# A change to a kernel

A Trainium2 kernel in raw Bass. Each change is traced through the code before it is run; then its result is given, and at the end why.

## The inputs

From the reference program:

~~~python
D_MODEL = 1024
BATCH = 1
SEQ = 256
DEPTH = 2
DEC_BATCH = 8
DEC_SEQ = 4
PAST_LEN = 2048
PAGE_SIZE = 128
CHUNK = 128
A_GROUPS = 8
A_GROUP_DIM = 128
D_A = A_GROUPS * A_GROUP_DIM
D_B = D_MODEL
CONV_W = 31
N_MEM = 256
M_HEADS = 4
M_HEAD_DIM = 256
D_M = M_HEADS * M_HEAD_DIM
PEER_HEADS = 8
PEER_KEY_DIM = 128
PEER_HALF = PEER_KEY_DIM // 2
N_KEYS = 128
N_EXPERTS = N_KEYS * N_KEYS
PEER_TOPK = 16
PEER_BLOCK = 256
EPS = 1e-6
SPLITS = [D_A, 2 * D_A, 2 * D_A + D_B, 2 * D_A + 2 * D_B, 2 * D_A + 2 * D_B + D_M,
          2 * D_A + 2 * D_B + D_M + D_MODEL, 2 * D_A + 2 * D_B + D_M + 2 * D_MODEL]
D_IN = 2 * D_A + 2 * D_B + D_M + 3 * D_MODEL
kernel_name = 'hybrid_sgu_conformer_peer_decoder_step'
_drawn_inputs = setup_inputs
def setup_inputs(seed: int = 0) -> dict:
    key = jax.random.key(seed)
    ks = iter(jax.random.split(key, 40))
    f32 = jnp.float32
    def nrm(shape, scale):
        return jax.random.normal(next(ks), shape, f32) * scale
    def gain(shape):
        return 1.0 + 0.05 * jax.random.normal(next(ks), shape, f32)
    return {
        'x_prompt': nrm((BATCH, SEQ, D_MODEL), 1.0),
        'x_sample': nrm((DEC_BATCH, DEC_SEQ, D_MODEL), 1.0),
        'mem_prompt': nrm((BATCH, N_MEM, D_MODEL), 1.0),
        'cache_mem_k': nrm((DEPTH, DEC_BATCH, N_MEM, M_HEADS, M_HEAD_DIM), 1.0),
        'cache_mem_v': nrm((DEPTH, DEC_BATCH, N_MEM, M_HEADS, M_HEAD_DIM), 1.0),
        'state_conv': nrm((DEPTH, DEC_BATCH, CONV_W - 1, D_B), 0.5),
        'norm_mix_g': gain((DEPTH, D_MODEL)),
        'w_in': nrm((DEPTH, D_MODEL, D_IN), D_MODEL ** -0.5),
        'a_ln_g': gain((DEPTH, D_A)),
        'a_ln_b': nrm((DEPTH, D_A), 0.02),
        'a_ws': nrm((DEPTH, A_GROUPS, CHUNK, CHUNK), 0.5 * CHUNK ** -0.5),
        'a_bs': gain((DEPTH, A_GROUPS, CHUNK)),
        'b_conv_w': nrm((DEPTH, CONV_W, D_B), CONV_W ** -0.5),
        'b_conv_b': nrm((DEPTH, D_B), 0.02),
        'b_ln_g': gain((DEPTH, D_B)),
        'b_ln_b': nrm((DEPTH, D_B), 0.02),
        'mem_norm_g': gain((DEPTH, D_MODEL)),
        'w_mem_k': nrm((DEPTH, D_MODEL, D_M), D_MODEL ** -0.5),
        'w_mem_v': nrm((DEPTH, D_MODEL, D_M), D_MODEL ** -0.5),
        'w_o_a': nrm((DEPTH, D_A, D_MODEL), D_A ** -0.5),
        'w_o_b': nrm((DEPTH, D_B, D_MODEL), D_B ** -0.5),
        'w_o_m': nrm((DEPTH, D_M, D_MODEL), D_M ** -0.5),
        'w_out': nrm((DEPTH, D_MODEL, D_MODEL), 0.5 * D_MODEL ** -0.5),
        'norm_ffn_g': gain((DEPTH, D_MODEL)),
        'peer_wq': nrm((DEPTH, D_MODEL, PEER_HEADS * PEER_KEY_DIM), D_MODEL ** -0.5),
        'peer_keys': nrm((DEPTH, PEER_HEADS, 2, N_KEYS, PEER_HALF), PEER_HALF ** -0.5),
        'peer_u': nrm((DEPTH, N_EXPERTS, D_MODEL), D_MODEL ** -0.5),
        'peer_v': nrm((DEPTH, N_EXPERTS, D_MODEL), (PEER_HEADS * PEER_TOPK) ** -0.5),
        'final_norm_g': gain((D_MODEL,)),
    }
def setup_inputs(seed=0):
    import zlib
    import numpy as np
    out = dict(_drawn_inputs(seed))
    spreads = {}
    factors = {'a_ln_b': 2.787,
     'a_bs': 4.172,
     'b_conv_b': 4.812,
     'b_ln_g': 3.731,
     'b_ln_b': 8.0,
     'norm_ffn_g': 3.812}
    for name, (base, spread) in spreads.items():
        noise = np.random.default_rng([zlib.crc32(name.encode()), seed]).standard_normal(out[name].shape)
        drawn = base * np.exp(spread * noise) if base else spread * noise
        out[name] = __import__('jax').numpy.asarray(drawn.astype(out[name].dtype))
    for name, factor in factors.items():
        out[name] = (out[name] * factor).astype(out[name].dtype)
    return out
~~~

## The kernel

This version passes the check below. Parts that the changes do not touch are left out, as marked.

~~~python
from contextlib import ExitStack
import numpy as np
import concourse.bass as bass
from concourse import mybir
F32 = mybir.dt.float32
U32 = mybir.dt.uint32
ALU = mybir.AluOpType
ACT = mybir.ActivationFunctionType
AX = mybir.AxisListType
P = 128
DEPTH = 2
D = 1024
KB = D // P
T_S = 32
NSEQ, DSEQ = 8, 4
TILES = 3
CONV_W = 31
PAST = CONV_W - 1
# ... lines 19 to 21 left out
PH, NK, TOPK = 8, 128, 16
NEXP = NK * NK
NEG = -3.0e38
PORTIONS = 2 * DEPTH
# ... lines 26 to 28 left out
STEPS = (8, 10)
FIRST = [sum(STEPS[i % 2] for i in range(m)) for m in range(PORTIONS + 1)]
NSTEP = FIRST[PORTIONS]
PAIRS = 8
SLOTS = 5
SCORE_SLOTS = 10
GROUP = []
# ... lines 36 to 47 left out
EARLY = [(1, "glu", i) for i in range(4)]
KEPT = [("va", 3)]
ITEMS = [it for m in range(PORTIONS) for it in items(m) if it not in EARLY and it[1] != "keys" and it[1:] not in KEPT]
ITEM = {it: n for n, it in enumerate(ITEMS)}
RING = 4
WKIND = [("glu", 8), ("mk", 4), ("mv", 4), ("q", 4), ("va", 4), ("ua", 4), ("mg", 24), ("mw", 24), ("out", 4), ("wq", 4)]
GATE, OWN = (0, 4, 8, 10, 16, 18), (2, 6, 12, 14, 20, 22)
WROW = {}
for _k, _c in WKIND:
    for _i in range(_c):
        WROW[_k, _i] = len(WROW)
NW = len(WROW)
PER = dict(
# ... lines 61 to 69 left out
    pe_mg=(24, 0), pe_proj=(0, 24), gsig=(6, 24), mg=(6, 24), pe_mt=(2, 0), mt=(2, 0), pe_out=(4, 4), xo=(4, 4),
# ... lines 71 to 77 stand in the diff
def freed(m, kind, i):
# ... lines 79 to 82 left out
def parts(p):
    h, across = (3.6, 4.4)[p], (3.5, 4.8)[p]
    kv = 6.9
    def some(name, cost, *numbers):
        return [(f"{name}{i}", cost) for i in numbers]
    def S(i):
        return some("S", 1.2, i)
    def T(i):
        return some("T", 0.8, i)
    def O(i):
        return some("O", 1.2, i)
# ... lines 94 to 101 stand in the diff
        out += O(0) + T(1) + S(3) + some("va", across, 1) + O(1) + T(2) + some("va", across, 2) + O(2) + T(3)
# ... lines 103 to 135 left out
    kind, i = last.rstrip("0123456789"), int(last[len(last.rstrip("0123456789")):])
# ... lines 137 to 154 left out
def build(nc, x_in, consts_in, mem_in, cache_in, state_in, w_in, small_in, vecs_in, fing_in, ws_in, wss_in,
          keys_in, uv_in, y_out, memk_out, memv_out, convp_out, convs_out, vn_out):
    with ExitStack() as ctx:
        def sb(name, shape, dt=F32):
            return ctx.enter_context(nc.sbuf_tensor(name, shape, dt))
        def sem(name):
            return ctx.enter_context(nc.semaphore(name))
        S = {name: sem("s_" + name) for name in tuple(PER) + RUN}
        w_landed = [sem(f"w_landed{i}") for i in range(RING)]
        uv_landed = [sem(f"uv_landed{i}") for i in range(SLOTS)]
# ... lines 165 to 174 stand in the diff
        spread_landed = sem("spread_landed")
# ... lines 176 to 181 stand in the diff
        ring = [ring_region[:, 2 * D * i:2 * D * (i + 1)] for i in range(RING)]
# ... lines 183 to 189 left out
        iota16 = consts[:, 2 * P + 32:2 * P + 48]
        small = sb("small", [P, KB * CONV_W + 6 * KB])
        wconv = small[:, 0:KB * CONV_W].rearrange("p (c w) -> p c w", c=KB)
        g_mix, g_mem, conv_b, bln_g, bln_b, g_ffn = (small[:, KB * (CONV_W + i):KB * (CONV_W + i + 1)] for i in range(6))
        vecs = sb("vecs", [P, P])
# ... lines 195 to 200 left out
        xnT, yMA, yB, merged = feature("xnT"), feature("yMA"), feature("yB"), feature("merged")
# ... lines 202 to 236 left out
        scores = sb("scores", [P, SCORE_SLOTS, 256])
        pick = sb("pick", [P, 512 + 244])
        cand, rest, onehot = pick[:, 0:256], pick[:, 256:512], pick[:, 0:512]
# ... lines 240 to 243 left out
        top_v, top_if, cand_v, ab_f = cut(32), cut(32), cut(16), cut(32)
        pick_k = ab_f
        eid_f, gexp, gate, hid, gel = cut(16), cut(16), cut(32), cut(32), cut(32)
# ... lines 247 to 253 stand in the diff
        rsum, rmax, nmax, rinv = (stat[:, 12 + 2 * i:14 + 2 * i] for i in range(4))
        mv = stat[:, 20:26].rearrange("p (t c) -> p t c", t=3)
        bnst = stat[:, 26:38]
        one, root_one = stat[:, 50:51], stat[:, 51:52]
        x_last, fing_last, y_last, fold_last = (phase[:, 3 * D + 256 * i:3 * D + 256 * (i + 1)] for i in range(4))
        fold_last = fold_last[:, 0:P]
        ssq_last, msq_last, rt_last, rstd_last = (stat[:, 52 + i:53 + i] for i in range(4))
# ... lines 261 to 263 left out
        ids = idx_u[:, 0:32]
        top_i = idx_u[:, 32:64]
        cand_i = idx_u[:, 64:80]
# ... lines 267 to 273 stand in the diff
        ROWS = (P, T_S)
        def landed(m, kind, i):
            if (m, kind, i) in EARLY:
                return early_landed[i], 16
            if (kind, i) in KEPT:
                return kept_landed[KEPT.index((kind, i))], 16 * (m // 2 + 1)
            if kind == "keys":
                return keys_landed, 16 * (m // 2 + 1)
# ... lines 282 to 287 stand in the diff
        def buf(m, kind, i):
            if (m, kind, i) in EARLY:
                return uvbuf[6 + i]
            if (kind, i) in KEPT:
                return kept[KEPT.index((kind, i))]
            return ring[ITEM[m, kind, i] % RING]
# ... lines 294 to 300 stand in the diff
                    if m % 2 == 0:
                        if m:
                            sp.wait_ge(S["pe_sc"], at("pe_sc", m, 0))
                        sp.dma_start(keys_buf[:, :], keys_in[P * l:P * (l + 1), :]).then_inc(keys_landed, 16)
# ... lines 305 to 317 left out
                to = ring[n % RING]
                if kind in ("ck", "cv"):
                    r = 2 * NSEQ * l + (NSEQ if kind == "cv" else 0) + i
                    sp.dma_start(to, cache_in[P * r:P * (r + 1), :]).then_inc(w_landed[n % RING], 16)
                else:
                    r = NW * l + WROW["mw" if m % 2 == 0 and kind == "mg" else kind, i]
# ... lines 324 to 329 stand in the diff
                if p == 0:
                    if m:
# ... lines 332 to 339 stand in the diff
                            sp.wait_ge(S["pe_so"], at("pe_so", m, 0))
# ... lines 341 to 388 left out
            sp.dma_start(y_out[:, 0:D], y_rows_buf[0]).then_inc(y_stored, 16)
            sp.wait_ge(y_rows, 2)
            sp.dma_start(y_out[0:T_S, 2 * D:3 * D], y_rows_buf[2]).then_inc(y_stored, 16)
# ... lines 392 to 404 stand in the diff
                s, k, b = t // PAIRS, t % PAIRS, t % SLOTS
                if t < PAIRS // 2:
                    pool.wait_ge(ids_first, 1)
# ... lines 408 to 412 left out
                    pool.wait_ge(S["pe_glu"], at("pe_glu", 1, 4 * (t - 2)))
# ... lines 414 to 425 stand in the diff
                    nc.gpsimd.indirect_dma_start(
                        out=uvbuf[2 * b + i], out_offset=None, in_=uv_in,
                        in_offset=bass.IndirectOffsetOnAxis(ap=ids[:, c:c + 1], axis=0),
                    ).then_inc(uv_landed[b], 16)
# ... lines 430 to 471 left out
        def _(act):
# ... lines 473 to 488 left out
            def mixing(m):
# ... lines 490 to 513 left out
                def mv(i):
                    yield place[f"mv{i}"]
                    act.wait_ge(S["pe_mv"], at("pe_mv", m, i + 1))
                    A(vmem[:, :, 256 * i:256 * (i + 1)], two(dense(m, f"mv{i}"), 256), ACT.Copy, "vm")
                def q(i):
                    yield place[f"q{i}"]
                    act.wait_ge(S["pe_q"], at("pe_q", m, i + 1))
                    A(yMA[:, 2 * i:2 * i + 2, 0:nt], two(dense(m, f"q{i}"), nt), ACT.Copy, "q")
# ... lines 522 to 533 left out
                def mixed(h):
                    yield place[f"O{h}"]
                    act.wait_ge(S["pe_o"], at("pe_o", m, h + 1))
                    A(yMA[:, 2 * h:2 * h + 2, 0:P], dense(m, f"O{h}")[:, 0:M].rearrange("p (c t) -> p c t", c=2), ACT.Copy, "o")
# ... lines 538 to 562 left out
                if p == 0:
# ... lines 564 to 572 left out
                    yield from mk(3)
# ... lines 574 to 589 stand in the diff
                    va(1)
# ... lines 591 to 715 left out
                def score(k):
                    yield place[f"sc{k}"]
                    n = FIRST[m] + k
# ... lines 719 to 735 stand in the diff
                        nc.scalar.activation(rms_step, vbank[0][:, 0:4], ACT.Copy).then_inc(rms_out, 1)
# ... lines 737 to 756 left out
            def diags(t):
# ... lines 758 to 760 left out
                if t >= 4:
                    act.wait_ge(S["v_used"], t - 3)
                for i in range(2):
# ... lines 764 to 769 stand in the diff
                act.wait_ge(S["xadd"], groups)
                nc.scalar.activation(y_rows_buf[t][rows], x[rows, t], ACT.Square, accum_out=ssq[rows, t:t + 1]).then_inc(sq_y, 1)
# ... lines 772 to 779 left out
            for m in range(PORTIONS):
                mix = first if m == 0 else stepper(mixing(m + 1)) if m + 1 < PORTIONS else None
# ... lines 782 to 787 stand in the diff
# ... lines 788 to 800 left out
                    if m == PORTIONS - 1 and u == 70:
# ... lines 802 to 809 stand in the diff
        def _(dve):
# ... lines 811 to 825 left out
            def mixing(m):
# ... lines 827 to 852 left out
                yield place["rows"]
# ... lines 854 to 860 stand in the diff
# ... lines 861 to 1167 left out
            def top16(vals, idx, src, scratch):
                V.max(vals[:, 0:8], src)
                dve.drain()
                V.max_index(idx[:, 0:8], vals[:, 0:8], src)
                V.match_replace(scratch, vals[:, 0:8], src, NEG)
                dve.drain()
                V.max(vals[:, 8:16], scratch)
# ... lines 1175 to 1185 stand in the diff
            def sum_pairs():
# ... lines 1187 to 1191 left out
            def shift(s):
# ... lines 1193 to 1197 left out
                V.tensor_scalar(ncmax, cand_v[:, 0:1], rms_step[:, s // 2:s // 2 + 1], -1.0, ALU.mult, ALU.mult).then_inc(S["cmax"], 1)
            def pick_pairs(s):
                sum_pairs()
# ... lines 1201 to 1243 stand in the diff
                V.tensor_scalar(ab_u[:, 16:32], cand_i, 15, None, ALU.bitwise_and)
# ... lines 1245 to 1262 left out
                V.tensor_scalar(ids[:, 16 * (s % 2):16 * (s % 2) + 16], eid_f, float(NEXP * l), None, ALU.add).then_inc(S["ids"], 1)
# ... lines 1264 to 1269 left out
            def dots(t):
# ... lines 1271 to 1276 left out
                else:
                    dve.wait_ge(uv_landed[b], 32 * (t // SLOTS + 1))
                for i in range(2):
                    c = 16 * (s % 2) + 2 * k + i
# ... lines 1281 to 1286 stand in the diff
                if s:
                    dve.wait_ge(S["diag"], PAIRS * (s - 1) + 4 * half + 4)
                V.tensor_tensor(gated_fold[:, 8 * half:8 * half + 8], fold.unsqueeze(1).to_broadcast([P, 8, 32]),
                                gate[:, c:c + 8].unsqueeze(2).to_broadcast([P, 8, 32]), ALU.mult).then_inc(S["scaled"], 1)
            def add_group(gg):
                m, t, _, r0 = GROUP[gg]
# ... lines 1293 to 1312 left out
            def last_rows():
                for q in range(4):
                    rows, cols = slice(32 * q, 32 * (q + 1)), slice(256 * q, 256 * (q + 1))
# ... lines 1316 to 1319 left out
            def last_norm():
# ... lines 1321 to 1326 stand in the diff
                V.reciprocal(rstd_last, rt_last)
                dve.drain()
                V.scalar_tensor_tensor(out=y_last, in0=x_last, scalar=rstd_last, in1=fing_last, op0=ALU.mult, op1=ALU.mult).then_inc(y_rows, 1)
# ... lines 1330 to 1339 stand in the diff
            pick_half(1, 0)
# ... lines 1341 to 1379 left out
        def _(pe):
            MM = nc.tensor.matmul
            def weights(m, kind, i):
                pe.wait_ge(*landed(m, kind, i))
                return buf(m, kind, i).rearrange("p (k c) -> p k c", k=KB)
# ... lines 1385 to 1409 left out
            def mixing(m):
# ... lines 1411 to 1427 left out
                def bank_for(name):
                    if TURN[p][name][1]:
                        of, k = emptied(m, name)
                        pe.wait_ge(S[of], k)
                    return dense(m, name)
                for c in range(KB):
# ... lines 1434 to 1446 stand in the diff
                        pe.wait_ge(S["memred"], 1)
                        MM(s_bank[0][:, 0:M], ones, rb_mem, start=True, stop=True).then_inc(S["pe_memsq"], 1)
# ... lines 1449 to 1461 left out
                def mv(i):
                    yield place[f"mv{i}"]
                    w, out = weights(m, "mv", i), bank_for(f"mv{i}")
                    for r in range(2):
                        ins = across(out[:, 256 * r:256 * (r + 1)], lambda k: memT[:, k, P * r:P * (r + 1)], w)
                    ins.then_inc(S["pe_mv"], 1)
                def q(i):
                    yield place[f"q{i}"]
                    w, out = weights(m, "q", i), bank_for(f"q{i}")
                    for b in range(2):
                        ins = down(out[:, 256 * b:256 * b + nt], w, b, tokens)
                    ins.then_inc(S["pe_q"], 1)
# ... lines 1474 to 1493 left out
                def att_out(h):
                    yield place[f"O{h}"]
                    pe.wait_ge(S["pt"], at("pt", m, h + 1))
                    if p:
                        pe.wait_ge(v_landed, 16 * (l + 1))
                    else:
                        pe.wait_ge(S["vm"], at("vm", m, h + 1))
                    out = bank_for(f"O{h}")
                    for d in range(2):
                        for i in range(2):
                            a = HD * h + P * d
                            ins = MM(out[:, P * d:P * (d + 1)], vmem[:, i, a:a + P], probT[h % 2][:, P * i:P * (i + 1)],
                                     start=i == 0, stop=i == 1)
                    ins.then_inc(S["pe_o"], 1)
# ... lines 1508 to 1543 left out
                if p == 0:
# ... lines 1545 to 1553 left out
                    yield from mk(3)
# ... lines 1555 to 1570 stand in the diff
                    yield from va(2)
# ... lines 1572 to 1615 left out
                def wide(out, i, rows):
                    pe.wait_ge(*landed(m, "mg", i))
                    w = buf(m, "mg", i).rearrange("p (k c) -> p k c", k=4)
                    for k in range(4):
                        ins = MM(out[:, :], rows[:, 4 * (i % 2) + k, 0:P], w[:, k, :], start=i % 2 == 0 and k == 0, stop=i % 2 == 1 and k == 3)
                    ins.then_inc(S["pe_mg"], 1)
# ... lines 1622 to 1626 left out
                def own_chunk(j, branch):
                    out = bank_for(f"pr{j}")
                    wide(out, OWN[j], branch)
                    wide(out, OWN[j] + 1, branch)
# ... lines 1631 to 1636 left out
                    ins.then_inc(S[name], 1)
# ... lines 1638 to 1644 stand in the diff
                    if m:
# ... lines 1646 to 1691 left out
                def merge_turn(i):
                    out = bank_for(f"mt{i}")
                    pe.wait_ge(S["mg"], at("mg", m, 5 + i))
                    for k in range(4):
                        ins = nc.tensor.transpose(out[:, P * k:P * (k + 1)], merged_rows[:, P * (4 * i + k):P * (4 * i + k + 1)], ident)
                    ins.then_inc(S["pe_mt"], 1)
                def first_out(i, r):
                    out, w = dense(0, f"out{i}"), buf(0, "out", i).rearrange("p (k c) -> p k c", k=KB)
                    pe.wait_ge(S["mt"], 1 + r)
                    for k in range(4 * r, 4 * r + 4):
                        ins = MM(out[:, 0:256], yMA[:, k, 0:P], w[:, k, :], start=k == 0, stop=k == KB - 1)
                    return ins
                def turn_quarter(i):
                    pe.wait_ge(S["xo"], i + 1)
                    for k in (2 * i, 2 * i + 1):
# ... lines 1707 to 1725 stand in the diff
                    turn_quarter(2)
# ... lines 1727 to 1756 left out
                if p == 0:
# ... lines 1758 to 1785 left out
                    yield place["pr4"]
# ... lines 1787 to 1793 stand in the diff
                else:
# ... lines 1795 to 1864 left out
                def score(k):
                    yield place[f"sc{k}"]
# ... lines 1867 to 1874 stand in the diff
                    yield place[f"wq{i}"]
                    if i == 0:
                        pe.wait_ge(S["xnt2"], at("xnt2", m, 2 + p))
# ... lines 1878 to 1890 left out
            def values(t):
                s, k, b = t // PAIRS, t % PAIRS, t % SLOTS
                gg = s // 2
# ... lines 1894 to 1903 stand in the diff
                                     start=first and i == 0, stop=last and i == 1)
                    ins.then_inc(S["v_used"], 1)
                    return
                for i in range(2):
                    for n in range(2):
                        c = 32 * (2 * i + n)
# ... lines 1910 to 1915 stand in the diff
# ... lines 1916 to 1924 left out
def kernel(**inputs):
    import concourse.bacc as bacc
    from concourse.bass_utils import run_bass_kernel_spmd
    I = {k: np.asarray(v) for k, v in inputs.items()}
    L = DEPTH
# ... lines 1930 to 1943 left out
        part = [w[:, :, D * i:D * (i + 1)] for i in range(8)]
# ... lines 1945 to 1952 left out
        wide = {}
# ... lines 1954 to 1966 left out
    small = np.concatenate([wc] + [chan(I[n]) for n in ("norm_mix_g", "mem_norm_g", "b_conv_b", "b_ln_g", "b_ln_b", "norm_ffn_g")], axis=2)
    vecs = np.stack([I["a_bs"], *(I[n].reshape(L, KB, P) for n in ("a_ln_g", "a_ln_b", "norm_ffn_g"))], axis=1)
    vecs = np.concatenate([vecs, np.zeros((L, 4, 32 - KB, P), vecs.dtype)], axis=2)
# ... lines 1970 to 1975 left out
    arrays = {
# ... lines 1977 to 1980 left out
        "uv_in": np.concatenate([I["peer_u"], I["peer_v"]], axis=2).reshape(-1, 2 * D),
# ... lines 1982 to 1988 stand in the diff
    args = {k: nc.dram_tensor(k, a.shape, mybir.dt.from_np(a.dtype), kind="ExternalInput").ap() for k, a in arrays.items()}
# ... lines 1990 to 1996 stand in the diff
# ... lines 1997 to 2001 left out
~~~

## The check

Each version is built for the chip and then run in the instruction-level simulator with its race detector on. The run must end, and the outputs must be finite and agree with the reference within bounds. A version can fail by a data race, a semaphore race, a deadlock, NaN or inf, wrong values, a read of memory that it has not written, or a refusal by the build. The simulator fills memory that was never written with NaN and refuses most reads of bytes that still belong to an earlier tile.

## Change 1, to the kernel above

~~~diff
--- before.py
+++ after.py
@@ -71,7 +71,7 @@
     memred=(1, 0), cred=(2, 0), pe_ffn=(1, 1), sq_f=(1, 2), ms_f=(1, 2), rt_f=(1, 2), xfrow=(2, 3), pe_xt2=(2, 3), xnt2=(2, 3),
     pe_wq=(4, 4), pq=(4, 4), pe_sc=STEPS, score=STEPS,
 )
-PER_0 = dict(xnt=8, pe_ffn=0, pe_xt2=4, xnt2=4)
+PER_0 = dict(score=STEPS[0] - 1, xnt=8, pe_ffn=0, pe_xt2=4, xnt2=4)
 RUN = ("ids", "cmax", "gexp", "scaled", "dots", "gel", "diag", "v_used", "xrep", "xadd")
 def at(name, m, k):
     return sum(PER_0.get(name, PER[name][0]) if i == 0 else PER[name][i % 2] for i in range(m)) + k
@@ -94,8 +94,8 @@
     out = [("rows", 4), ("tr", 6)] + some("glu", h, *range(8))
     if p == 0:
         out += some("mk", kv, 0) + some("q", h, 0) + some("mk", kv, 1) + S(0) + some("q", h, 1) + some("mk", kv, 2) + S(1) + T(0)
-        out += some("q", h, 2) + some("mk", kv, 3) + S(2) + T(1) + some("mv", kv, 0) + O(0) + some("q", h, 3) + T(2) + S(3)
-        out += some("mv", kv, 1) + O(1) + some("mv", kv, 2) + O(2) + T(3) + some("mv", kv, 3) + some("va", across, 0, 1) + O(3)
+        out += some("q", h, 2) + some("mk", kv, 3) + S(2) + T(1) + some("mv", kv, 0) + some("q", h, 3) + O(0) + T(2) + S(3)
+        out += some("mv", kv, 1, 2) + O(1) + T(3) + some("mv", kv, 3) + O(2) + some("va", across, 0, 1) + O(3)
         out += some("va", across, 2, 3)
     else:
         out += some("q", h, 0) + S(0) + some("q", h, 1) + S(1) + some("q", h, 2, 3) + T(0) + S(2) + some("va", across, 0)
@@ -165,10 +165,10 @@
         x_landed = [sem(f"x_landed{t}") for t in range(TILES)]
         early_landed = [sem(f"early_landed{i}") for i in range(len(EARLY))]
         kept_landed = [sem(f"kept_landed{i}") for i in range(len(KEPT))]
-        row_landed, half_scored, half_out = sem("row_landed"), sem("half_scored"), sem("half_out")
+        row_landed, half_scored, first_read = sem("row_landed"), sem("half_scored"), sem("first_read")
         ids_first, pe_rms, rms_out = sem("ids_first"), sem("pe_rms"), sem("rms_out")
-        keys_landed, rms_spread = sem("keys_landed"), sem("rms_spread")
-        consts_landed, small_landed = sem("consts_landed"), sem("small_landed")
+        keys_landed, rms_spread, half_landed, ones_set = sem("keys_landed"), sem("rms_spread"), sem("half_landed"), sem("ones_set")
+        consts_landed, small_landed, vecs_landed = sem("consts_landed"), sem("small_landed"), sem("vecs_landed")
         mem_landed, state_landed, ws_landed = sem("mem_landed"), sem("state_landed"), sem("ws_landed")
         k_stored, v_stored, k_landed, v_landed = sem("k_stored"), sem("v_stored"), sem("k_landed"), sem("v_landed")
         fing_landed, y_rows = sem("fing_landed"), sem("y_rows")
@@ -176,6 +176,7 @@
         conv_stored, vn_stored, y_stored = sem("conv_stored"), sem("vn_stored"), sem("y_stored")
         sq_y, ms_y, rt_y, one_set = sem("sq_y"), sem("ms_y"), sem("rt_y"), sem("one_set")
         pe_last, u_landed = sem("pe_last"), sem("u_landed")
+        first_dot, first_gel, first_diag, first_landed = sem("first_dot"), sem("first_gel"), sem("first_diag"), sem("first_landed")
         uv_region = sb("uv", [P, 2 * SLOTS * 2 * D])
         uvbuf = [uv_region[:, 2 * D * i:2 * D * (i + 1)] for i in range(2 * SLOTS)]
         ring_region = sb("ring", [P, RING * 2 * D])
@@ -247,7 +248,8 @@
         gsum, grec, ncmax = cut(1), cut(1), cut(1)
         diag = sb("diag", [P, 4, 2, 32])
         gated_fold = sb("gated_fold", [P, 2 * PAIRS, 32])
-        cand2 = gated_fold[:, 0:PAIRS].rearrange("p c t -> p (c t)")
+        best, best_rest = gated_fold[:, 0:2].rearrange("p c t -> p (c t)"), gated_fold[:, 2:4].rearrange("p c t -> p (c t)")
+        oh_best = gated_fold[:, 4:8].rearrange("p c t -> p (c t)").rearrange("p (h k a) -> p h k a", h=2, a=8)
         stat = sb("stat", [P, 60])
         rms_step = stat[:, 56:60]
         ssq, msq, rt, rstd = (stat[:, 3 * i:3 * i + 3] for i in range(4))
@@ -267,7 +269,8 @@
         ab_u = idx_u[:, 80:112]
         bank = [ctx.enter_context(nc.psum_tensor(f"bank{i}", [P, 512], F32)) for i in range(8)]
         vbank, turn, s_bank, t_bank = bank[0:2], bank[2:5], bank[5:7], bank[7]
-        quarter_bank = (vbank[0], vbank[1], t_bank, s_bank[1])
+        quarter_bank = (turn[0], turn[1], turn[2], t_bank)
+        out_bank = (vbank[0], vbank[1], s_bank[0], s_bank[1])
         def score_bank(m, k):
             return (t_bank, turn[1] if m else vbank[1]) if k % 2 else s_bank
         block = ctx.enter_context(nc.Block())
@@ -282,6 +285,8 @@
             n = ITEM[m, kind, i]
             return w_landed[n % RING], 16 * (n // RING + 1)
         def dense(m, name):
+            if m == 0 and name[:3] == "out":
+                return out_bank[int(name[3:])]
             return turn[TURN[m % 2][name][0] % 3]
         def two(out, n):
             return out[:, :].rearrange("p (b c) -> p b c", b=2)[:, :, 0:n]
@@ -294,7 +299,7 @@
         @block.sync
         def _(sp):
             def load(m, kind, i):
-                if (m, kind, i) in EARLY:
+                if (m, kind, i) in EARLY or (m, kind, i) == ITEMS[0]:
                     return
                 l = m // 2
                 if kind == "keys":
@@ -324,6 +329,10 @@
                     sp.dma_start(to, w_in[P * r:P * (r + 1), :]).then_inc(w_landed[n % RING], 16)
             sp.dma_start(x[:, 0], x_in[:, 0]).then_inc(x_landed[0], 16)
             sp.dma_start(consts[:, :], consts_in).then_inc(consts_landed, 16)
+            sp.dma_start(small[:, :], small_in[0:P, :]).then_inc(small_landed, 16)
+            first_piece = w_in[P * WROW["glu", 0]:P * (WROW["glu", 0] + 1), :]
+            sp.dma_start(ring[0][:, 0:D], first_piece[:, 0:D]).then_inc(half_landed, 16)
+            sp.dma_start(ring[0][:, D:2 * D], first_piece[:, D:2 * D]).then_inc(w_landed[0], 16)
             for m in range(PORTIONS):
                 l, p = m // 2, m % 2
                 rows_l = slice(P * l, P * (l + 1))
@@ -332,8 +341,8 @@
                         sp.wait_ge(S["yb"], at("yb", m, 0))
                         sp.wait_ge(S["pe_sgu"], at("pe_sgu", m, 0))
                         sp.wait_ge(S["pe_ffn"], at("pe_ffn", m, 0))
-                    sp.dma_start(small[:, :], small_in[rows_l, :]).then_inc(small_landed, 16)
-                    sp.dma_start(vecs[:, :], vecs_in[rows_l, :]).then_inc(small_landed, 16)
+                        sp.dma_start(small[:, :], small_in[rows_l, :]).then_inc(small_landed, 16)
+                    sp.dma_start(vecs[:, :], vecs_in[rows_l, :]).then_inc(vecs_landed, 16)
                 for n, it in enumerate(items(m)):
                     if p == 0 and n == 4:
                         if m:
@@ -392,13 +401,12 @@
             sp.wait_ge(y_rows, 3)
             sp.dma_start(y_out[0:96, D:2 * D], y_rows_buf[1][0:96]).then_inc(y_stored, 16)
             sp.wait_ge(y_rows, 4)
-            for q in range(4):
-                sp.dma_start(y_out[96:P, D + 256 * q:D + 256 * (q + 1)], y_last[32 * q:32 * (q + 1)]).then_inc(y_stored, 16)
+            sp.dma_start(y_out[:, TILES * D:TILES * D + 256], y_last).then_inc(y_stored, 16)
             sp.wait_ge(k_stored, DEPTH * 16)
             sp.wait_ge(v_stored, DEPTH * 16)
             sp.wait_ge(conv_stored, DEPTH * 32)
             sp.wait_ge(vn_stored, DEPTH * 16)
-            sp.wait_ge(y_stored, 16 * (TILES + 4))
+            sp.wait_ge(y_stored, 16 * (TILES + 1))
         @block.gpsimd
         def _(pool):
             def gather(t):
@@ -414,12 +422,12 @@
                 if t >= SLOTS:
                     pool.wait_ge(S["v_used"], t - SLOTS + 1)
                 if t == PAIRS * NSTEP - 1:
-                    for half, landed_half in ((0, u_landed), (1, uv_landed[b])):
+                    for half in range(2):
                         for i in range(2):
                             nc.gpsimd.indirect_dma_start(
                                 out=uvbuf[2 * b + i][:, D * half:D * (half + 1)], out_offset=None, in_=uv_in.rearrange("e (h d) -> (e h) d", h=2),
                                 in_offset=bass.IndirectOffsetOnAxis(ap=ids_last[:, 2 * half + i:2 * half + i + 1], axis=0),
-                            ).then_inc(landed_half, 16)
+                            ).then_inc(u_landed if half == 0 else (first_landed, uv_landed[b])[i], 16)
                     return
                 for i in range(2):
                     c = 16 * (s % 2) + 2 * k + i
@@ -574,16 +582,16 @@
                     yield from turned(1)
                     yield from mv(0)
                     weigh(2)
+                    yield from q(3)
                     yield from mixed(0)
-                    yield from q(3)
                     yield from turned(2)
                     yield from mv(1)
                     weigh(3)
+                    yield from mv(2)
                     yield from mixed(1)
-                    yield from mv(2)
-                    yield from mixed(2)
                     yield from turned(3)
                     yield from mv(3)
+                    yield from mixed(2)
                     yield place["va0"]
                     va(0)
                     yield place["va1"]
@@ -719,17 +727,14 @@
                     act.wait_ge(S["pe_sc"], at("pe_sc", m, k + 1))
                     if n >= SCORE_SLOTS:
                         act.wait_ge(S["cmax"], n - SCORE_SLOTS + 1)
-                    for b in (0, 1) if n else (1,):
+                    for b in range(2):
                         ins = nc.scalar.activation(scores[:, n % SCORE_SLOTS, NK * b:NK * (b + 1)], score_bank(m, k)[b][:, 0:NK], ACT.Copy)
                     ins.then_inc(S["score"], 1)
                 for i in range(4):
                     yield place[f"wq{i}"]
                     act.wait_ge(S["pe_wq"], at("pe_wq", m, i + 1))
                     A(pqT[:, 2 * i:2 * i + 2, 0:nt], two(turn[i % 3], nt), ACT.Copy, "pq")
-                    if m == 0 and i == 0:
-                        act.wait_ge(half_scored, 1)
-                        nc.scalar.activation(scores[:, 0, 0:NK], score_bank(0, 0)[0][:, 0:NK], ACT.Copy).then_inc(half_out, 1)
-                    if i == 1:
+                    if m and i == 1:
                         yield from score(0)
                     if m == 0 and i == 1:
                         act.wait_ge(pe_rms, 1)
@@ -764,6 +769,17 @@
                     c = 2 * k + i
                     ins = nc.scalar.activation(diag[:, t % 4, i], gated_fold[:, c], ACT.Copy, scale=gel[:, 16 * (s % 2) + c:16 * (s % 2) + c + 1])
                 ins.then_inc(S["diag"], 1)
+            def last_pair(t):
+                s, k = t // PAIRS, t % PAIRS
+                act.wait_ge(S["scaled"], 2 * s + k // 4 + 1)
+                act.wait_ge(S["v_used"], t - 3)
+                for i in range(2):
+                    c = 2 * k + i
+                    g = gel[:, 16 * (s % 2) + c:16 * (s % 2) + c + 1]
+                    act.wait_ge((first_dot, S["dots"])[i], (1, t + 1)[i])
+                    nc.scalar.activation(g, hid[:, 16 * (s % 2) + c:16 * (s % 2) + c + 1], ACT.Gelu).then_inc((first_gel, S["gel"])[i], 1)
+                    act.wait_ge((first_gel, S["gel"])[i], (1, t + 1)[i])
+                    nc.scalar.activation(diag[:, t % 4, i], gated_fold[:, c], ACT.Copy, scale=g).then_inc((first_diag, S["diag"])[i], 1)
             before = sum(GROUPS[i % 2] for i in range(PORTIONS - 1))
             def final(t, rows, groups):
                 act.wait_ge(S["pe_sc"], at("pe_sc", PORTIONS, 0))
@@ -782,6 +798,9 @@
                 for u in range(PAIRS * STEPS[m % 2]):
                     t = PAIRS * FIRST[m] + u
                     s, k = t // PAIRS, t % PAIRS
+                    if t == PAIRS * NSTEP - 1:
+                        last_pair(t)
+                        break
                     act.wait_ge(S["dots"], t + 1)
                     c = 16 * (s % 2) + 2 * k
                     A(gel[:, c:c + 2], hid[:, c:c + 2], ACT.Gelu, "gel")
@@ -802,8 +821,6 @@
                         final(1, slice(0, 96), before + 4)
                         final_root(1, slice(0, 96), 2)
             nc.scalar.activation(root_one, one, ACT.Sqrt)
-            act.wait_ge(S["xadd"], before + 5)
-            nc.scalar.activation(y_last, x_last, ACT.Square, accum_out=ssq_last).then_inc(sq_y, 1)
             act.wait_ge(ms_y, 4)
             nc.scalar.activation(rt_last, msq_last, ACT.Sqrt).then_inc(rt_y, 1)
         @block.vector
@@ -854,7 +871,7 @@
                 if m != 1:
                     norm_rows(m)
                 yield place["tr"]
-                dve.wait_ge(small_landed, 32 * (l + 1))
+                dve.wait_ge(small_landed, 16 * (l + 1))
                 if m == 0:
                     dve.wait_ge(rms_spread, 1)
                     V.tensor_copy(rb[:, 0:P], s_bank[1][:, 0:P])
@@ -1175,11 +1192,9 @@
                 dve.drain()
                 V.max_index(idx[:, 8:16], vals[:, 8:16], scratch)
             def pick_half(s, half):
-                if s == 0 and half == 0:
-                    dve.wait_ge(half_out, 1)
-                elif s == 0 or half == 0:
+                if half == 0:
                     m = next(i for i in range(PORTIONS) if s < FIRST[i + 1])
-                    dve.wait_ge(S["score"], at("score", m, s - FIRST[m] + 1))
+                    dve.wait_ge(S["score"], at("score", m, s - FIRST[m] + 1 if m else s))
                     dve.drain()
                 top16(top_v[:, 16 * half:16 * half + 16], top_i[:, 16 * half:16 * half + 16],
                       scores[:, s % SCORE_SLOTS, NK * half:NK * (half + 1)], rest[:, NK * half:NK * (half + 1)])
@@ -1201,43 +1216,58 @@
                 top16(cand_v, cand_i, cand, rest)
                 dve.drain()
                 shift(s)
-            def experts(s, l, a, b):
+            def experts(a, b, rows, oh, to):
                 n = b - a
-                V.tensor_scalar(ab_u[:, a:b], cand_i[:, a:b], 4, None, ALU.logical_shift_right)
-                V.tensor_scalar(ab_u[:, 16 + a:16 + b], cand_i[:, a:b], 15, None, ALU.bitwise_and)
-                dve.drain()
-                pick2, ab2 = (v.rearrange("p (h k) -> p h k", h=2)[:, :, a:b] for v in (ab_f, ab_u))
-                V.tensor_copy(pick2, ab2)
-                dve.drain()
-                oh = onehot.rearrange("p (h k a) -> p h k a", h=2, a=16)
+                V.tensor_scalar(ab_u[:, a:b], cand_i[:, a:b], {8: 3, 16: 4}[rows], None, ALU.logical_shift_right)
+                V.tensor_scalar(ab_u[:, 16 + a:16 + b], cand_i[:, a:b], rows - 1, None, ALU.bitwise_and)
+                dve.drain()
+                pick2, ab2, top2 = (v.rearrange("p (h k) -> p h k", h=2) for v in (ab_f, ab_u, top_if))
+                V.tensor_copy(pick2[:, :, a:b], ab2[:, :, a:b])
+                dve.drain()
                 for half in range(2):
-                    c = 16 * half
-                    V.tensor_tensor(oh[:, half, a:b], ab_f[:, c + a:c + b].unsqueeze(2).to_broadcast([P, n, 16]),
-                                    iota16.unsqueeze(1).to_broadcast([P, n, 16]), ALU.is_equal)
+                    V.tensor_tensor(oh[:, half], pick2[:, half, a:b].unsqueeze(2).to_broadcast([P, n, rows]),
+                                    iota16[:, 0:rows].unsqueeze(1).to_broadcast([P, n, rows]), ALU.is_equal)
                 dve.drain()
                 for half in range(2):
-                    part = oh[:, half, a:b]
-                    V.tensor_tensor(part, part, top_if[:, 16 * half:16 * half + 16].unsqueeze(1).to_broadcast([P, n, 16]), ALU.mult)
-                dve.drain()
-                for half in range(2):
-                    V.tensor_reduce(pick_k[:, 16 * half + a:16 * half + b], oh[:, half, a:b], AX.X, ALU.add)
+                    V.tensor_tensor(oh[:, half], oh[:, half], top2[:, half, 0:rows].unsqueeze(1).to_broadcast([P, n, rows]), ALU.mult)
+                dve.drain()
+                V.tensor_reduce(pick2[:, :, a:b], oh, AX.X, ALU.add)
                 dve.drain()
                 V.scalar_tensor_tensor(out=eid_f[:, a:b], in0=pick_k[:, a:b], scalar=float(NK), in1=pick_k[:, 16 + a:16 + b], op0=ALU.mult, op1=ALU.add)
                 dve.drain()
-                return V.tensor_scalar(ids[:, 16 * (s % 2) + a:16 * (s % 2) + b], eid_f[:, a:b], float(NEXP * l), None, ALU.add)
+                V.tensor_copy(ids[:, a:b], eid_f[:, a:b]).then_inc(to, 1)
             def pick_first():
+                src = [score_bank(0, 0)[half][:, 0:NK] for half in range(2)]
+                rest2 = rest[:, NK:2 * NK]
+                dve.wait_ge(half_scored, 1)
+                top16(top_v[:, 0:16], top_i[:, 0:16], src[0], rest[:, 0:NK])
+                dve.wait_ge(S["pe_sc"], 1)
+                V.max(top_v[:, 16:24], src[1])
+                dve.drain()
+                V.max_index(top_i[:, 16:24], top_v[:, 16:24], src[1])
+                V.tensor_tensor(best.rearrange("p (a b) -> p a b", a=8), top_v[:, 0:8].unsqueeze(2).to_broadcast([P, 8, 8]),
+                                top_v[:, 16:24].unsqueeze(1).to_broadcast([P, 8, 8]), ALU.add)
+                dve.drain()
+                V.max(cand_v[:, 0:8], best)
+                V.tensor_copy(top_if.rearrange("p (h k) -> p h k", h=2)[:, :, 0:8], top_i.rearrange("p (h k) -> p h k", h=2)[:, :, 0:8])
+                dve.drain()
+                V.max_index(cand_i[:, 0:8], cand_v[:, 0:8], best)
+                dve.drain()
+                experts(0, 8, 8, oh_best, ids_first)
+                V.match_replace(rest2, top_v[:, 16:24], src[1], NEG).then_inc(first_read, 1)
+                V.match_replace(best_rest, cand_v[:, 0:8], best, NEG)
+                dve.drain()
+                V.max(top_v[:, 24:32], rest2)
+                dve.drain()
+                V.max_index(top_i[:, 24:32], top_v[:, 24:32], rest2)
                 sum_pairs()
-                V.max(cand_v[:, 0:8], cand)
-                dve.drain()
-                V.max_index(cand_i[:, 0:8], cand_v[:, 0:8], cand)
-                V.match_replace(cand2, cand_v[:, 0:8], cand, NEG)
-                dve.drain()
-                experts(0, 0, 0, 8).then_inc(ids_first, 1)
-                V.max(cand_v[:, 8:16], cand2)
-                dve.drain()
-                V.max_index(cand_i[:, 8:16], cand_v[:, 8:16], cand2)
-                dve.drain()
-                experts(0, 0, 8, 16).then_inc(S["ids"], 1)
+                V.tensor_copy(cand.rearrange("p (a b) -> p a b", a=16)[:, 0:8, 0:8], best_rest.rearrange("p (a b) -> p a b", a=8))
+                dve.drain()
+                V.max(cand_v[:, 8:16], cand)
+                dve.drain()
+                V.max_index(cand_i[:, 8:16], cand_v[:, 8:16], cand)
+                dve.drain()
+                experts(8, 16, 16, onehot[:, 0:256].rearrange("p (h k a) -> p h k a", h=2, a=16), S["ids"])
                 shift(0)
             def pick_experts(s, l):
                 V.tensor_scalar(ab_u[:, 0:16], cand_i, 4, None, ALU.logical_shift_right)
@@ -1281,6 +1311,8 @@
                     u = uvbuf[2 * b + i][:, 0:D]
                     ins = V.tensor_tensor_reduce(out=u, in0=u, in1=xrep[gg % 2][:, :], scale=1.0, scalar=0.0,
                                                  op0=ALU.mult, op1=ALU.add, accum_out=hid[:, c:c + 1])
+                    if t == PAIRS * NSTEP - 1 and i == 0:
+                        ins.then_inc(first_dot, 1)
                 ins.then_inc(S["dots"], 1)
             def scale_fold(s, half):
                 c = 16 * (s % 2) + 8 * half
@@ -1321,6 +1353,9 @@
                 gg = len(GROUP) - 1
                 dve.wait_ge(S["v_used"], 2 * PAIRS * (gg + 1))
                 V.tensor_tensor(x_last, x_last, vbank[gg % 2][:, 0:256], ALU.add).then_inc(S["xadd"], 1)
+                dve.drain()
+                V.tensor_tensor_reduce(out=y_last, in0=x_last, in1=x_last, scale=1.0, scalar=0.0,
+                                       op0=ALU.mult, op1=ALU.add, accum_out=ssq_last).then_inc(sq_y, 1)
                 dve.wait_ge(pe_last, 1)
                 V.tensor_scalar(msq_last, s_bank[0][:, 0:1], 1.0 / D, EPS, ALU.mult, ALU.add).then_inc(ms_y, 1)
                 dve.wait_ge(rt_y, 4)
@@ -1330,10 +1365,9 @@
             def layer(s):
                 return next(i for i in range(PORTIONS) if s < FIRST[i + 1]) // 2
             V.memset(one, 1.0).then_inc(one_set, 1)
+            V.memset(yB[:, 0, 0:P], 1.0).then_inc(ones_set, 1)
             dve.wait_ge(consts_landed, 16)
             stepper(mixing(0))(1e9)
-            pick_half(0, 0)
-            pick_half(0, 1)
             pick_first()
             first = stepper(mixing(1))
             first(PLACE[1]["tr"])
@@ -1434,13 +1468,18 @@
                     yield place[f"glu{c}"]
                     if c == 0 and m:
                         pe.wait_ge(S["xnt"], at("xnt", m, 2 + p))
-                    w, out = weights(m, "glu", c), bank_for(f"glu{c}")
-                    if c == 0 and m == 0:
+                    if c or m:
+                        w, out = weights(m, "glu", c), bank_for(f"glu{c}")
+                    else:
+                        w, out = buf(0, "glu", 0).rearrange("p (k c) -> p k c", k=KB), bank_for("glu0")
+                        pe.wait_ge(half_landed, 16)
                         for k in range(KB):
+                            if k == KB // 2:
+                                pe.wait_ge(*landed(0, "glu", 0))
                             pe.wait_ge(S["xnt"], k + 1)
                             ins = MM(out[:, 0:nt], w[:, k, 0:P], tokens(k), start=k == 0, stop=k == KB - 1)
                         ins.then_inc(S["pe_glu"], 1)
-                    else:
+                    if c or m:
                         down(out[:, 0:nt], w, 0, tokens).then_inc(S["pe_glu"], 1)
                     down(out[:, 256:256 + nt], w, 1, tokens).then_inc(S["pe_glu"], 1)
                     if m == 0 and c == 4:
@@ -1555,16 +1594,16 @@
                     yield from att_scores(2)
                     yield from att_turn(1)
                     yield from mv(0)
+                    yield from q(3)
                     yield from att_out(0)
-                    yield from q(3)
                     yield from att_turn(2)
                     yield from att_scores(3)
                     yield from mv(1)
+                    yield from mv(2)
                     yield from att_out(1)
-                    yield from mv(2)
-                    yield from att_out(2)
                     yield from att_turn(3)
                     yield from mv(3)
+                    yield from att_out(2)
                     yield from va(0)
                     yield from va(1)
                     yield from att_out(3)
@@ -1638,7 +1677,7 @@
                 def norm_v_gain():
                     yield place["lng"]
                     if m:
-                        pe.wait_ge(small_landed, 32 * (l + 1))
+                        pe.wait_ge(vecs_landed, 16 * (l + 1))
                         spread(LN_G, "pe_lng")
                 def norm_v_bias():
                     yield place["lnb"]
@@ -1707,19 +1746,17 @@
                         ins = nc.tensor.transpose(quarter_bank[i][:, P * (k % 2):P * (k % 2 + 1)], x[:, 0, P * k:P * (k + 1)], ident)
                     ins.then_inc(S["pe_xt2"], 1)
                 def first_tail():
-                    merge_turn(0)
-                    for i in range(2):
+                    for i in range(4):
                         pe.wait_ge(*landed(0, "out", i))
-                        bank_for(f"out{i}")
                         first_out(i, 0)
-                    merge_turn(1)
-                    for i in range(2):
+                        if i == 1:
+                            merge_turn(1)
+                        if i < 2:
+                            continue
+                        if i == 2:
+                            first_out(0, 1).then_inc(S["pe_out"], 1)
+                            first_out(1, 1).then_inc(S["pe_out"], 1)
                         first_out(i, 1).then_inc(S["pe_out"], 1)
-                    for i in (2, 3):
-                        w, out = weights(0, "out", i), bank_for(f"out{i}")
-                        for k in range(KB):
-                            ins = MM(out[:, 0:256], yMA[:, k, 0:P], w[:, k, :], start=k == 0, stop=k == KB - 1)
-                        ins.then_inc(S["pe_out"], 1)
                         if i == 2:
                             turn_quarter(0)
                             turn_quarter(1)
@@ -1787,7 +1824,13 @@
                     pe.wait_ge(S["yb"], at("yb", m, 8))
                     own_chunk(4, yB)
                     yield place["pr5"]
-                    own_chunk(5, yB)
+                    if m:
+                        own_chunk(5, yB)
+                    else:
+                        out = bank_for("pr5")
+                        wide(out, OWN[5], yB)
+                        merge_turn(0)
+                        wide(out, OWN[5] + 1, yB)
                     for i in range(2 if m else 0):
                         yield place[f"mt{i}"]
                         merge_turn(i)
@@ -1867,8 +1910,10 @@
                     if k == 0:
                         pe.wait_ge(*landed(m, "keys", 0))
                     pe.wait_ge(S["pq"], at("pq", m, 2 if k == 0 else 4))
-                    if k >= 2:
-                        pe.wait_ge(S["score"], at("score", m, k - 1))
+                    if m == 0 and k == 2:
+                        pe.wait_ge(first_read, 1)
+                    elif k >= 2:
+                        pe.wait_ge(S["score"], at("score", m, k - 1 if m else k - 2))
                     half_score(m, k, 0)
                     half_score(m, k, 1).then_inc(S["pe_sc"], 1)
                 for i in range(0 if m else 2, 4):
@@ -1894,10 +1939,15 @@
                 first, last = s % 2 == 0 and k == 0, s % 2 == 1 and k == PAIRS - 1
                 if first and gg >= 2:
                     pe.wait_ge(S["xadd"], gg - 1)
-                pe.wait_ge(S["diag"], t + 1)
-                pe.wait_ge(uv_landed[b], 32 * (t // SLOTS + 1))
+                final = t == PAIRS * NSTEP - 1
+                if not final:
+                    pe.wait_ge(S["diag"], t + 1)
+                    pe.wait_ge(uv_landed[b], 32 * (t // SLOTS + 1))
                 if gg == len(GROUP) - 1:
                     for i in range(2):
+                        if final:
+                            pe.wait_ge((first_diag, S["diag"])[i], (1, t + 1)[i])
+                            pe.wait_ge((first_landed, uv_landed[b])[i], (16, 32 * (t // SLOTS) + 16)[i])
                         for q in range(4):
                             c = D + 256 * q
                             ins = MM(vbank[gg % 2][32 * q:32 * (q + 1), 0:256], diag[:, t % 4, i], uvbuf[2 * b + i][:, c:c + 256],
@@ -1910,6 +1960,9 @@
                         ins = MM(vbank[gg % 2][c:c + 32, :], diag[:, t % 4, i], uvbuf[2 * b + i][:, D + 512 * n:D + 512 * (n + 1)],
                                  start=first, stop=last)
                 ins.then_inc(S["v_used"], 1)
+            pe.wait_ge(ones_set, 1)
+            for _ in range(8):
+                MM(t_bank[:, 0:P], yB[:, 0, 0:P], yB[:, 0, 0:P], start=True, stop=True)
             pe.wait_ge(consts_landed, 16)
             stepper(mixing(0))(1e9)
             first = stepper(mixing(1))
@@ -1982,7 +2035,7 @@
     }
     arrays = {k: np.ascontiguousarray(a) for k, a in arrays.items()}
     outs = {
-        "y_out": (P, 3 * D), "memk_out": (L * P, 2 * D), "memv_out": (L * P, 2 * D), "convp_out": (L * P, KB * PAST),
+        "y_out": (P, 3 * D + 256), "memk_out": (L * P, 2 * D), "memv_out": (L * P, 2 * D), "convp_out": (L * P, KB * PAST),
         "convs_out": (L * P, KB * NSEQ * (PAST + DSEQ)), "vn_out": (L * T_S, D),
     }
     nc = bacc.Bacc("TRN2", target_bir_lowering=False, num_devices=1, dynamic_dma_scratch_size=4096)
@@ -1990,7 +2043,8 @@
     args.update({k: nc.dram_tensor(k, s, F32, kind="ExternalOutput").ap() for k, s in outs.items()})
     build(nc, **args)
     r = run_bass_kernel_spmd(nc, [arrays], core_ids=[0]).results[0]
-    y = r["y_out"].reshape(P, TILES, D)
+    y = r["y_out"][:, 0:TILES * D].reshape(P, TILES, D).copy()
+    y[96:P, 1] = r["y_out"][:, TILES * D:].reshape(4, 32, 256).transpose(1, 0, 2).reshape(32, D)
     y_prompt = np.concatenate([y[:, 0], y[:, 1]])[None]
     y_sample = y[:T_S, 2].reshape(NSEQ, DSEQ, D)
     mk = r["memk_out"].reshape(L, P, KB, M).transpose(0, 3, 2, 1).reshape(L, 1, M, HEADS, HD)
~~~

### Trace

1. Hunks in order.
- `PER_0` gains `score=7`.
- In portion 0, q3, O0, mv2, O1 and O2 move.
- New semaphores: `first_read`, `half_landed`, `ones_set`, `vecs_landed`, `first_dot`, `first_gel`, `first_diag`, `first_landed`.
- `best`, `best_rest` and `oh_best` are views of `gated_fold`.
- `quarter_bank` becomes turn 0, 1, 2 and `t_bank`. `out_bank` becomes vbank 0, 1 and s_bank 0, 1.
- SP loads `small` early, and glu0 early in halves. `vecs` gets its own semaphore.
- The y tail is one DMA, and `y_out` widens by 256.
- The last gather splits its semaphores.
- ACT: score 0 of portion 0 is dropped, and `last_pair` is added.
- DVE: `tr` wait, `pick_half`, `experts`, `pick_first`, `last_norm`, ones memset.
- PE: glu0 by halves, `norm_v_gain` wait, `first_tail`, pr5 with mt0 inside, score waits, last values, eight warm-up matmuls.
- Host: the y unpack changes.

2. Glu0. `half_landed` reaches 16 for `ring[0][:, 0:D]`, which is k 0 to 3 of 256 columns. At k=4 the wait is `landed(0,"glu",0)`, which is `w_landed[0]` at 16 and is incremented only by the second half. The second `down` then reads both halves after both waits. `ITEMS[0]` is skipped in `load`, so the slot's total stays 16 and later counts hold.

3. Score counts. Portion 0 now makes 7 score increments, k=1 to 7. For s=1, `at("score",0,s)` = 1; for s=7 it is 7. For s=8, m=1, `at` = 7+0+1 = 8, which matches. The PE at k=3 waits for score 1, meaning k=1 was copied from the same banks. At k=2 it waits for `first_read`, incremented by the last read of `src[1]`. Reads of `src[0]` precede it behind drains, so s_bank is free.

4. `pick_first` values. The top 8 sums have (a+1)(b+1) at most 8, so they lie in the 8 by 8 block. 64 floats fit `gated_fold[:,0:2]`, 64 fit `2:4`, and 128 = 2·8·8 fit `4:8`. Shift 3 and mask 7 suit the row of 8. The second pass replaces `cand[0:8,0:8]` with `best_rest`, whose eight winners are NEG, and uses shift 4 and mask 15. `oh` there has 2·8·16 = 256 elements over `cand`, already read and drained. PSUM reads have one tensor input each. `ids` for layer 0 needs no offset.

5. Last pair: t = 8·36−1 = 287, b = 2, t//5 = 57. Earlier uses of slot 2 (t = 2 to 282) give 57·32, and i=1 waits for that plus 16. `first_landed` gets 16. `u_landed` still gets 32. `diag[:,3]` is reused after `v_used` ≥ 284. ACT waits on `first_gel` and on `gel` before each reads `g`. All increments have one waiter path; nothing is short.

6. Tail norm. ACT's square and its `xadd` wait go; DVE now does it after a drain, and `sq_y` still increments once. `y_last` is written before the final result overwrites it. `y_stored` is 3+1 DMAs, and the host reshape (4,32,256) matches quadrant q holding columns 256q.

7. `first_tail`. i=0: `first_out(0,0)` in vbank0. i=1: `first_out(1,0)` in vbank1, then merge_turn(1). i=2: (2,0) in s_bank0, then (0,1), (1,1), (2,1) with three increments. i=3 uses s_bank1. Open groups are in separate banks, so no `first_mm` clears another's bits. Four out pieces fit the four ring slots. Does mt0 inside pr5 deadlock? It needs `mg` 5, which comes from pr4, already issued.

8. Can turn 0 and 1 be overwritten by wq0 and wq1 before `xnt2` has read the quarters? The portion 0 wq0 and wq1 code is left out, so this stays open and carries no finding.

9. Warm-up: `ones_set` orders the memset of `yB` before the PE reads. Later `t_bank` writes are by the PE, which completes matmuls in order. What else touches `yB` early is left out.

10. `small` and `vecs`. Before, both DMAs incremented `small_landed`, and DVE at `tr` waited for `32 * (l + 1)`. Every PE step behind `xnt` therefore also followed the landing of `vecs`. Now DVE waits for `16 * (l + 1)`, which the `small` DMA alone supplies. `vecs` is loaded afterwards with `.then_inc(vecs_landed, 16)`.

11. Who waits on `vecs_landed`? It is a new name, so every use is in the diff. The only wait is in `norm_v_gain`, under `if m:`. With m=0 that branch is skipped, and its `spread(LN_G, "pe_lng")` too. `mixing(0)` runs whole before `mixing(1)`, so the first such wait comes in portion 1.

12. Does portion 0 read `vecs`? It holds `a_bs`, `a_ln_g`, `a_ln_b` and `norm_ffn_g`, and portion 0 computes layer 0's gated branch, which needs the first three. `PER_0` gives no zero for the gain spread, so it is evidently done elsewhere for m=0. The exact line is left out. It cannot name `vecs_landed`. If it waited on `small_landed` at 32, it would hang instead, because the second `small` load belongs to m=2.

13. Could a later weight's semaphore cover it? The glu1 and later pieces are issued after `vecs` on the same SP queue, and the PE waits for them. The Trainium skill's DMA page says completion is not FIFO per issuing engine and that a reader must wait on that DMA's own semaphore. So by that page issue order alone does not close this; whether the later weights' semaphores cover `vecs` stays open.

14. Weighing. Counts, banks and values of steps 2 to 7 hold. The removed transitive wait leaves the portion 0 reads of `vecs` unordered against the DMA write, on every schedule, though the reading line is not printed. Step 8 is a second possible race. A hang from a hidden old wait is less likely, since the other two waits were adjusted. Forecast: a data race on `vecs`. The doubt is the hidden reader, and whether the detector takes one queue's DMAs as ordered.

Verdict before the run: it fails with a data race (chance of passing: 40 in 100).

### Result

The version passed the check. It also gave the right result on a Trainium2 chip.

## Why change 1 passed

A near version failed with a semaphore race:

~~~text
SemaphoreRace: Activation (I-3164) increments semaphore 185:s_score from 1 to 2 and is not ordered after PE (I-12422)'s wait for it >= 1, which can be met by DVE (I-6696) (incremented it to 1) and also by this update: on hardware the wait may pass after either.
~~~

From that version to this one:

~~~diff
--- before.py
+++ after.py
@@ -72,5 +72,5 @@
     pe_wq=(4, 4), pq=(4, 4), pe_sc=STEPS, score=STEPS,
 )
-PER_0 = dict(xnt=8, pe_ffn=0, pe_xt2=4, xnt2=4)
+PER_0 = dict(score=STEPS[0] - 1, xnt=8, pe_ffn=0, pe_xt2=4, xnt2=4)
 RUN = ("ids", "cmax", "gexp", "scaled", "dots", "gel", "diag", "v_used", "xrep", "xadd")
 def at(name, m, k):
@@ -166,5 +166,5 @@
         early_landed = [sem(f"early_landed{i}") for i in range(len(EARLY))]
         kept_landed = [sem(f"kept_landed{i}") for i in range(len(KEPT))]
-        row_landed, half_scored = sem("row_landed"), sem("half_scored")
+        row_landed, half_scored, first_read = sem("row_landed"), sem("half_scored"), sem("first_read")
         ids_first, pe_rms, rms_out = sem("ids_first"), sem("pe_rms"), sem("rms_out")
         keys_landed, rms_spread, half_landed, ones_set = sem("keys_landed"), sem("rms_spread"), sem("half_landed"), sem("ones_set")
@@ -1195,5 +1195,5 @@
                 if half == 0:
                     m = next(i for i in range(PORTIONS) if s < FIRST[i + 1])
-                    dve.wait_ge(S["score"], at("score", m, s - FIRST[m] + 1))
+                    dve.wait_ge(S["score"], at("score", m, s - FIRST[m] + 1 if m else s))
                     dve.drain()
                 top16(top_v[:, 16 * half:16 * half + 16], top_i[:, 16 * half:16 * half + 16],
@@ -1255,5 +1255,5 @@
                 dve.drain()
                 experts(0, 8, 8, oh_best, ids_first)
-                V.match_replace(rest2, top_v[:, 16:24], src[1], NEG).then_inc(S["score"], 1)
+                V.match_replace(rest2, top_v[:, 16:24], src[1], NEG).then_inc(first_read, 1)
                 V.match_replace(best_rest, cand_v[:, 0:8], best, NEG)
                 dve.drain()
@@ -1911,6 +1911,8 @@
                         pe.wait_ge(*landed(m, "keys", 0))
                     pe.wait_ge(S["pq"], at("pq", m, 2 if k == 0 else 4))
-                    if k >= 2:
-                        pe.wait_ge(S["score"], at("score", m, k - 1))
+                    if m == 0 and k == 2:
+                        pe.wait_ge(first_read, 1)
+                    elif k >= 2:
+                        pe.wait_ge(S["score"], at("score", m, k - 1 if m else k - 2))
                     half_score(m, k, 0)
                     half_score(m, k, 1).then_inc(S["pe_sc"], 1)
~~~

The easiest place to break was the handover of `s_bank` from score 0 to score 2 in portion 0. DVE reads score 0 straight from PSUM, and PE writes those banks again at k=2.

In the near version the last read did `.then_inc(S["score"], 1)`, and PE waited for `S["score"]` at 1. ACT's copy of score 1 increments the same semaphore and waits for `pe_sc`, not for that DVE read. The message names these parties: DVE raised it to 1, and ACT's increment could also meet PE's wait. PE could then likely have overwritten `src[1]` while DVE still had to read it (that overwrite: not run).

Now `V.match_replace(rest2, top_v[:, 16:24], src[1], NEG).then_inc(first_read, 1)` has its own semaphore, and PE waits for `first_read` at k=2. `s_score` keeps only ACT's seven increments in portion 0. `PER_0` has `score=STEPS[0] - 1`, PE waits for `k - 2` and DVE for `s`: k=3 waits for 1, s=7 for 7, and s=8 for 7+0+1=8.

The deciding rule comes from the message: a wait must not be able to pass on an increment that it did not count, unless that increment is ordered after the wait or after the increments that the wait counted.

The trace in hindsight. Steps 12 and 14 went wrong. Step 12 says portion 0 "needs the first three" and that the gain spread "is evidently done elsewhere for m=0". A read of `vecs` was assumed there, with no wait covering it, and no printed line shows either. The printed code shows only that the transitive cover through `small_landed` went away and that `norm_v_gain` skips its spread under `if m:`. This supports an open question. Step 14's "on every schedule" had no basis, and the simulator reported no such race. What orders any portion 0 read of `vecs` stays unshown.

Step 3 reached the right lines, and its counts 7, 1 and 8 recount correctly. It did not ask who else increments `s_score`. The printed `score` on ACT and the new `first_read` show why the split was needed. The other counts, 287, slot 2 and 57·32 plus 16, also hold. Step 8's `quarter_bank` question stayed open; no race was reported there.

To carry over. When a second engine takes over one reading of a shared buffer, check that its release does not increment a semaphore that another engine also increments unordered, where a wait could be met by either increment; with a separate semaphore, recount every wait on the old one from the first portion on.
